# A change to a kernel

A Trainium2 kernel in raw Bass. Each change is traced through the code before it is run; then its result is given, and at the end why.

## The inputs

From the reference program:

~~~python
D_MODEL = 1024
BATCH = 1
SEQ = 128
DEPTH = 4
DEC_BATCH = 1
DEC_SEQ = 128
PAST_LEN = 128
GRID_W = 64
MIXER_KINDS = ('attn', 'mlstm', 'gla')
N_MIXERS = 3
EPS = 1e-6
ATT_HEADS = 16
ATT_KV_HEADS = 4
ATT_GROUP = ATT_HEADS // ATT_KV_HEADS
HEAD_DIM = D_MODEL // ATT_HEADS
WINDOW = 128
Q_BLOCK = 128
ROPE_BASE = 10000.0
MLSTM_HEADS = 8
MLSTM_DK = D_MODEL // MLSTM_HEADS
MLSTM_DV = 2 * D_MODEL // MLSTM_HEADS
MLSTM_CHUNK = 64
CONV_W = 3
GLA_HEADS = 4
GLA_DK = D_MODEL // 2 // GLA_HEADS
GLA_DV = D_MODEL // GLA_HEADS
GLA_GATE_RANK = 16
GLA_TAU = 16.0
GLA_CHUNK = 16
N_EXPERTS = 16
N_GROUPS = 4
EXPERTS_PER_GROUP = N_EXPERTS // N_GROUPS
TOP_K = 2
D_EXPERT = D_MODEL // 2
kernel_name = 'hybrid_dit_attn_mlstm_gla_moe_step'
~~~

The reference program's inputs, by name, type and shape:

~~~text
x_prompt: float32 [1, 128, 1024]
x_sample: float32 [1, 128, 1024]
cache_k_0: float32 [1, 128, 4, 64]
cache_v_0: float32 [1, 128, 4, 64]
state_mlstm_C_1: float32 [1, 2, 8, 256, 128]
state_mlstm_n_1: float32 [1, 2, 8, 128]
state_mlstm_m_1: float32 [1, 2, 8]
state_gla_S_2: float32 [1, 2, 4, 128, 256]
cache_k_3: float32 [1, 128, 4, 64]
cache_v_3: float32 [1, 128, 4, 64]
c: float32 [1, 1024]
c_ctx: float32 [1024]
w_mod: float32 [4, 1024, 6144]
b_mod: float32 [4, 6144]
norm1_g: float32 [4, 1024]
norm2_g: float32 [4, 1024]
final_g: float32 [1024]
router_w: float32 [1024, 16]
router_b: float32 [16]
moe_wg: float32 [4, 16, 1024, 512]
moe_wu: float32 [4, 16, 1024, 512]
moe_wd: float32 [4, 16, 512, 1024]
attn0_w_qkv: float32 [1024, 1536]
attn0_sink: float32 [16]
attn0_w_o: float32 [1024, 1024]
mlstm1_w_in: float32 [1024, 6176]
mlstm1_b_gates: float32 [32]
mlstm1_conv: float32 [3, 2048]
mlstm1_norm_g: float32 [2048]
mlstm1_w_out: float32 [2048, 1024]
gla2_w_in: float32 [1024, 3072]
gla2_w_a1: float32 [2, 1024, 16]
gla2_w_a2: float32 [2, 16, 512]
gla2_b_a: float32 [2, 512]
gla2_norm_g: float32 [1024]
gla2_w_out: float32 [1024, 1024]
attn3_w_qkv: float32 [1024, 1536]
attn3_sink: float32 [16]
attn3_w_o: float32 [1024, 1024]
~~~

## The kernel

This version passes the check below. Parts that the changes do not touch are left out, as marked.

~~~python
from contextlib import ExitStack
import numpy as np
import concourse.bass as bass
from concourse import mybir
F32 = mybir.dt.float32
I32 = mybir.dt.int32
BF16 = mybir.dt.bfloat16
ALU = mybir.AluOpType
ACT = mybir.ActivationFunctionType
AX = mybir.AxisListType
P = 128
D = 1024
T = 128
N2 = 2 * T
# ... lines 15 to 17 left out
HEADS, KV, HD = 16, 4, 64
# ... lines 19 to 21 left out
FE = 512
# ... lines 23 to 28 left out
def constants():
# ... lines 30 to 40 left out
    half, nf = HD // 2, HD // 4
    inv = 10000.0 ** (-np.arange(nf, dtype=np.float32) / np.float32(nf))
    f = i % HD
    pos = np.where(f[:, None] < half, (i // 64)[None, :], (i % 64)[None, :]).astype(np.float32)
# ... lines 45 to 48 left out
    for m in range(P):
        if m % half < nf:
# ... lines 51 to 148 left out
STEP = {name: (sem, i + 1) for sem, names in STEPS.items() for i, name in enumerate(names)}
def program(nc, I, O):
    with ExitStack() as ctx:
# ... lines 152 to 154 left out
        def S(name):
            name = STEP[name][0] if name in STEP else name
            if name not in sems:
                sems[name] = ctx.enter_context(nc.semaphore(name))
            return sems[name]
        PS = ctx.enter_context(nc.psum_tensor("PS", [P, 8, 512], F32))
# ... lines 161 to 203 left out
        def bank(b, lo=0, hi=512):
            return PS[:, b, lo:hi]
# ... lines 206 to 213 left out
        BANKS = ((4, 5), (6, 7))
# ... lines 215 to 219 left out
        SG = ar(4096, FE)
        HID = ar(4608, FE)
        HTS = ar(5120, FE // P, P)
# ... lines 223 to 289 left out
        def serial(eng):
            count = {}
            def run(ins, sem):
                sem = STEP[sem][0] if sem in STEP else sem
                ins.then_inc(S(sem), 1)
                count[sem] = count.get(sem, 0) + 1
                eng.wait_ge(S(sem), count[sem])
            return run
        def wait(eng, sem, v):
            if not isinstance(v, int) or v > 0:
                eng.wait_ge(S(sem), v)
# ... lines 301 to 314 left out
        def used(n):
            kind, l, c = CHUNKS[n]
            a = l // 3
            return {"mod": lambda: ("mod_rows", 12 * l + c + 1),
# ... lines 319 to 328 left out
                    "wd": lambda: ("down", 2 * (NPAIR * l + c % NPAIR) + 2)}[kind]()
# ... lines 330 to 359 left out
        def _(sp):
# ... lines 361 to 404 left out
            sp.wait_ge(S("down"), 2 * NPAIR * DEPTH)
# ... lines 406 to 448 left out
        def _(act):
            run = serial(act)
            A = nc.scalar.activation
            def load(dst, src, sem):
                act.dma_start(dst, src).then_inc(S(sem), 16)
# ... lines 454 to 544 left out
            def mlstm():
# ... lines 546 to 620 left out
                def root(half):
                    run(A(mRT[:, :, 4 * half:4 * half + 4], mSS[:, :, 4 * half:4 * half + 4], ACT.Sqrt, bias=c_("eps"), scale=1.0 / MDV), "l_root")
                def scaled(half):
                    act.wait_ge(S("l_rn"), half + 1)
                    for h in range(4 * half, 4 * half + 4):
# ... lines 626 to 662 left out
            def gla():
# ... lines 664 to 708 left out
                def root(half):
                    run(A(gRT[:, :, 2 * half:2 * half + 2], gSS[:, :, 2 * half:2 * half + 2], ACT.Sqrt, bias=c_("eps"), scale=1.0 / GDV), f"g_root{half}")
                def scaled(half):
                    after(act, f"g_rn{half}")
                    for s in range(2):
                        run(A(gZ[:, s, 2 * half], bank(2 * half, GDV * s, GDV * s + GDV), ACT.Copy, scale=gRN[:, s, 2 * half:2 * half + 1]), "g_za")
# ... lines 715 to 724 left out
            def moe(l):
# ... lines 726 to 734 left out
                def evac(dst, src, func, sem, value):
                    A(dst, src, func).then_inc(S(sem), 1)
                    act.wait_ge(S(sem), value)
# ... lines 738 to 740 left out
                def pair(n, par, more=True, first=False):
                    here = BANKS[par]
# ... lines 743 to 745 left out
                    evac(SG, bank(here[0]), ACT.Silu, "silu", n + 1)
                    if more:
                        wts(n + 1, 1 - par, here[1])
                    for j in range(2):
                        act.wait_ge(S("down"), 2 * n + j + 1)
                        evac(YS[:, 512 * j:512 * j + 512], bank(here[j]), ACT.Copy, "ys", 2 * n + j + 1)
# ... lines 752 to 763 left out
                with act.If(nx > 0):
                    with act.Fori(0, nx) as i:
                        act.wait_ge(S("x_t"), x_step(before, i, "x_up"))
                        evac(SG[:, 0:256], bank(6, 0, 256), ACT.Silu, "x_a", x_step(before, i, "x_silu"))
# ... lines 768 to 787 left out
        def _(pe):
            mm, tp = pe.matmul, pe.transpose
            def group(out, pairs, sem=None, first=True, final=True):
# ... lines 791 to 793 left out
                if sem:
                    ins.then_inc(S(sem), 1)
# ... lines 796 to 842 left out
            def attention(a, l):
# ... lines 844 to 854 left out
                def query(m, half):
                    w = landed(pe, POS["qkv", l, m // 4])
                    if half == 0 and m >= 2:
                        pe.wait_ge(S("a_rope"), 8 * a + m - 1)
                    for k in range(4 * half, 4 * half + 4):
                        ins = mm(bank(5 + m % 2, 0, N2), w[:, k, P * (m % 4):P * (m % 4) + P], H[:, k], start=(k == 0), stop=(k == KD - 1))
                    if half:
# ... lines 862 to 950 left out
            def out_proj(sem, base, n0, src, r, begun=0):
                for c in range(2):
                    w = landed(pe, n0 + c)
                    for m in range(4 * c, 4 * c + 4):
# ... lines 955 to 957 left out
                        group(bank(m % 4, 0, N2), list(zip(tile(w, m % 4), [src[:, k] for k in range(KD)]))[k0:], sem, first=(k0 == 0))
            def mlstm():
# ... lines 960 to 990 left out
                def columns():
                    rows = [mRM[0:40, 0, 0:T], mRM[0:40, 0, T:N2], mEM[0:40, 0:T], mEM[0:40, T:N2], mSC[0:40, T:N2], mROW[0:40, 2, 0:T]]
                    after(pe, "l_rowexp")
                    for i, row in enumerate(rows):
                        tp(bank(6, 40 * i, 40 * i + 40), row, ident[0:40, 0:40])
# ... lines 996 to 1071 left out
                def turn_z(half):
                    for u in range(4):
                        if half:
                            pe.wait_ge(S("l_hn"), 2 * u + 2)
                        h = 4 * half + u
# ... lines 1077 to 1123 left out
            def gla():
# ... lines 1125 to 1211 left out
                def turn_back(half):
                    pe.wait_ge(S("g_za"), 2 * half + 2)
                    pe.wait_ge(S("g_zv"), 2 * half + 2)
                    for h in (2 * half, 2 * half + 1):
# ... lines 1216 to 1219 left out
                turn_scores(0)
                turn_scores(1)
                s0 = landed(pe, POS["s0", 2, 0])
                pe.wait_ge(S("g_qxm"), 2)
                pe.wait_ge(S("g_s_sb"), 2)
                output(0)
                output(1)
                mod_cols(3)
                output(2)
                output(3)
                turn_back(0)
                state(2, 0)
                state(3, 1)
                pe.wait_ge(S("mod"), mod_done(3))
                turn_back(1)
                w = landed(pe, POS["gout", 2, 0])
                for r in range(2):
                    pe.wait_ge(S("g_on"), 4 * r + 4)
                    for m in ((2, 3, 0, 1), (0, 1, 2, 3))[r]:
                        if r == 0 and m == 0:
                            pe.wait_ge(S("g_s_sb"), 4)
                        ins = group(bank(m, 0, N2), [(w[:, k, P * m:P * m + P], gOG[:, k]) for k in range(4 * r, 4 * r + 4)], None, first=(r == 0), final=(r == 1))
                        if r:
                            ins.then_inc(S("g_y"), 1)
                w = landed(pe, POS["gout", 2, 1])
                for m in range(4):
                    pe.wait_ge(S("x"), KD * 5 + m + 1)
                    group(bank(m, 0, N2), zip(tile(w, m), [gOG[:, k] for k in range(KD)]), "g_y")
            def moe(l):
                n0 = POS["wg", l, 0]
                n = 2 * l + 1
                if l == 0:
                    pe.wait_ge(S("load_g"), 16 * 8)
                for k in range(KD):
                    h_ready(n, k)
                    for s in range(2):
                        ins = mm(bank(4 + s, 0, NE), H[:, k, T * s:T * s + T], RW[:, k], start=(k == 0), stop=(k == KD - 1))
                ins.then_inc(S("logit"), 1)
                for s in range(2):
                    for c in range(2):
                        for k in range(4 * c, 4 * c + 4):
                            ins = tp(bank(2 * s + c, P * (k % 4), P * (k % 4) + P), H[:, k, T * s:T * s + T], ident)
                        ins.then_inc(S("ht"), 1)
                warm(WARM[2])
                pe.wait_ge(S("routed"), l + 1)
                M = RT[:, 384:416].rearrange("p (s e) -> p s e", s=2)
                mm(bank(5, 0, NE), c_("lt"), M[:, 0], start=True, stop=True)
                mm(bank(5, NE, 2 * NE), c_("lt"), M[:, 1], start=True, stop=False)
                mm(bank(5, NE, 2 * NE), ones, M[:, 0], start=False, stop=True)
                mm(PS[0:1, 5, 32:48], ones[:, 0:1], M[:, 0], start=True, stop=False)
                mm(PS[0:1, 5, 32:48], ones[:, 0:1], M[:, 1], start=False, stop=True).then_inc(S("rank"), 1)
                pe.wait_ge(S("ht_sb"), 4 * (l + 1))
                def pick(out, rows, onehot, first, final):
                    return mm(out, rows, onehot, start=first, stop=final, skip_group_check=True)
                def gather(banks, sem):
                    for k in range(KD):
                        for s in range(2):
                            ins = pick(bank(banks[k // 4], P * (k % 4), P * (k % 4) + P), HT[:, s, P * k:P * k + P],
                                       PB[:, s].rearrange("p e t -> p (e t)"), s == 0, s == 1)
                        if k in (3, 7):
                            ins.then_inc(S(sem), 1)
                def turn_x(banks, par, sem):
                    for k in range(KD):
                        ins = tp(bank(banks[k // 4], P * (k % 4), P * (k % 4) + P), HT[:, par, P * k:P * k + P], ident)
                        if k in (3, 7):
                            ins.then_inc(S(sem), 1)
                def slot_id():
                    pe.wait_ge(S("onehot"), 2 * (l + 1))
                    for p in range(1, NPAIR):
                        for s in range(2):
                            ins = mm(bank(3, p, p + 1), OH[:, s, p].rearrange("t y n -> t (y n)"), TID[:, s:s + 1], start=(s == 0), stop=(s == 1))
                    ins.then_inc(S("slot_id"), 1)
                def turn_w(b, sem):
                    for s in range(2):
                        ins = tp(bank(b, T * s, T * s + T), WB[:, s].rearrange("p e t -> p (e t)"), ident)
                    ins.then_inc(S(sem), 1)
                def up(ws, b, sem, ready=None):
                    for k in range(KD):
                        if ready is not None and k == KD // 2:
                            pe.wait_ge(S("xg"), ready)
# ... lines 1300 to 1307 stand in the diff
                    for f in fs:
                        for e, w in enumerate(ws):
                            ins = mm(PS[64 * e:64 * e + 64, b, :], HTS[:, f, 64 * e:64 * e + 64], w[:, f, 512 * j:512 * j + 512], start=(f == 0), stop=(f == 3))
                    return ins
                def scatter(par, sem=None, first=False, ts=range(8)):
                    for t in ts:
                        ins = pick(bank(t // 2, N2 * (t % 2), N2 * (t % 2) + N2), YS[:, P * t:P * t + P], WTS[:, par, 0:N2],
                                   first and t % 2 == 0, True)
                        if sem and t % 2:
                            ins.then_inc(S(sem), 1)
                def pair(n, par, i, first=False, more=True):
                    here, there = BANKS[par], BANKS[1 - par]
                    pe.wait_ge(S("xg"), 2 * n + 1)
                    def turned_rows():
                        pe.wait_ge(S(f"slot_rows{1 - par}"), 8 * i + (48 * l + 8 if par else 64 * l + 16))
                        turn_x(there, 1 - par, "gather")
                    for g in range(2):
                        ws = [landed(pe, n0 + 6 * i + 2 * g + e) for e in range(2)]
                        up(ws, here[g], "up", 2 * n + 2 if g == 0 else None)
                        if first and g == 0:
                            slot_id()
                        if not first and g == 0:
                            if i == 1:
                                pe.wait_ge(S("idx"), l + 1)
                            pe.wait_ge(S("ys"), 2 * n)
# ... lines 1333 to 1340 stand in the diff
                        pe.wait_ge(S("pw"), 4 * n + (4 * l + 12))
                        turn_w(here[1], "turn_w")
                    pe.wait_ge(S("hts"), n + 1)
                    ws = [landed(pe, n0 + 6 * i + 4 + e) for e in range(2)]
                    down(ws, 0, here[0]).then_inc(S("down"), 1)
                    if more:
                        pe.wait_ge(S("wts"), n + 2)
                    down(ws, 1, here[1], (0, 1))
                    if first:
                        turned_rows()
                    down(ws, 1, here[1], (2, 3)).then_inc(S("down"), 1)
                q0 = NPAIR * l
                warm(WARM[3])
                pe.wait_ge(S("pw"), 36 * l + 4)
                gather(BANKS[1], "gather")
                pe.wait_ge(S("pw"), 36 * l + 8)
                turn_w(2, "turn_w")
                pair(q0, 0, 0, first=True)
                for i in range(1, NPAIR):
                    pair(q0 + i, i % 2, i, more=(i + 1 < NPAIR))
                pe.wait_ge(S("ys"), 2 * (q0 + 8))
                scatter(1, "scatter")
                pe.wait_ge(S("table"), l + 1)
                nx = pe.value_load(EXI[0:1, 16:17], min_val=0, max_val=8)
                before = pe.value_load(EXI[0:1, 17:18], min_val=1, max_val=64)
                with pe.If(nx > 0):
                    with pe.Fori(0, nx) as i:
                        pe.wait_ge(S("back"), 32 * (l + 1))
                        pe.wait_ge(S("x_v"), x_step(before, i, "x_pw"))
                        for k in range(KD):
                            for s in range(2):
                                ins = pick(bank(4, 64 * k, 64 * k + 64), HT[:, s, P * k:P * k + P], PB[:, s, 0], s == 0, s == 1)
                        ins.then_inc(S("x_t"), 1)
                        turn_w(5, "x_t")
                        pe.wait_ge(S("x_v"), x_step(before, i, "x_xg"))
                        for j, w in enumerate(("wg", "wu")):
                            pe.wait_ge(S(f"x_landed{j}"), 16 * before + 16 * i)
                            w = slot_view(w, SLOT[n0 + 39 + j])
                            for k in range(KD):
                                for y in range(2):
                                    ins = mm(PS[64 * y:64 * y + 64, 6 + j, 0:256], XG[:, k, 64 * y:64 * y + 64], w[:, k, 256 * y:256 * y + 256], start=(k == 0), stop=(k == KD - 1))
                            ins.then_inc(S("x_t"), 1)
                        pe.wait_ge(S("x_v"), x_step(before, i, "x_hid"))
                        for f in range(2):
                            ins = tp(bank(4, P * f, P * f + P), HID[:, P * f:P * f + P], ident)
                        ins.then_inc(S("x_t"), 1)
                        pe.wait_ge(S("x_v"), x_step(before, i, "x_hts"))
                        pe.wait_ge(S("x_landed2"), 16 * before + 16 * i)
                        wd = slot_view("wd", SLOT[n0 + 41])
                        for f in range(4):
                            for c in range(2):
                                ins = mm(PS[64 * c:64 * c + 64, 5, :], HTS[:, f % 2, 64 * (f // 2):64 * (f // 2) + 64], wd[:, f, 512 * c:512 * c + 512], start=(f == 0), stop=(f == 3))
                        ins.then_inc(S("x_down"), 1)
                        pe.wait_ge(S("scatter"), 4 * (l + 1))
                        pe.wait_ge(S("x_a"), x_step(before, i, "x_ys"))
                        for t in range(4):
                            for c in range(2):
                                ins = pick(bank(2 * c + t // 2, N2 * (t % 2), N2 * (t % 2) + N2), YS[64 * c:64 * c + 64, P * t:P * t + P], WTS[64 * c:64 * c + 64, 0, 0:N2], False, True)
                        ins.then_inc(S("x_scatter"), 1)
            pe.wait_ge(S("x"), 8)
            for c in range(4):
                if c == 2:
                    sumsq(0)
                mod_rows(0, c)
            mod_cols(0)
            for l in range(DEPTH):
                if l:
                    sumsq(2 * l)
                    warm(WARM[0])
                (lambda: attention(l // 3, l), mlstm, gla)[l % 3]()
                sumsq(2 * l + 1)
                warm(WARM[1])
                pe.wait_ge(S("x"), KD * (2 * l + 2))
                moe(l)
            for k in range(KD):
                pe.wait_ge(S("x"), KD * 2 * DEPTH + k + 1)
                for s in range(2):
                    ins = tp(bank(4 + 2 * s + k // 4, P * (k % 4), P * (k % 4) + P), X[:, k, T * s:T * s + T], ident)
                    if k % 4 == 3:
                        ins.then_inc(S("yT"), 1)
        @block.vector
        def _(v):
            run = serial(v)
            tt, ts, stt = v.tensor_tensor, v.tensor_scalar, v.scalar_tensor_tensor
            run(v.memset(PT, 0.0), "zero_rows")
            v.nop().then_inc(S("x_v"), 9)
            after(v, "prmT")
            run(v.tensor_copy(PRM[:, :], bank(4, 0, NPR)), "prm")
# ... lines 1429 to 1461 left out
            def residual(sem, base, l, vec, src, each=1):
                for m in range(KD):
                    v.wait_ge(S(sem), base + m // each + 1)
# ... lines 1465 to 1520 left out
            def mlstm():
# ... lines 1522 to 1604 left out
                def scale(half):
                    v.wait_ge(S("l_root"), half + 1)
                    run(v.reciprocal(mRN[:, :, 4 * half:4 * half + 4], mRT[:, :, 4 * half:4 * half + 4]), "l_rn")
                    for h in range(4 * half, 4 * half + 4):
                        run(ts(mZ[1][:, h], mZ[1][:, h], mRN[:, 1, h:h + 1], None, ALU.mult), "l_zs1")
                def gated(half):
                    for m in range(8 * half, 8 * half + 8):
# ... lines 1612 to 1634 left out
            def gla():
# ... lines 1636 to 1700 left out
                mods(3)
                def scaled(half):
                    h = 2 * half + 1
                    after(v, f"g_root{half}")
                    run(v.reciprocal(gRN[:, :, 2 * half:2 * half + 2], gRT[:, :, 2 * half:2 * half + 2]), f"g_rn{half}")
                    for s in range(2):
                        run(ts(gZ[:, s, h], bank(h, GDV * s, GDV * s + GDV), gRN[:, s, h:h + 1], None, ALU.mult), "g_zv")
                def gated(half):
                    for m in range(4 * half, 4 * half + 4):
                        v.wait_ge(S("g_zt"), m // 2 + 1)
                        run(stt(gOG[:, m], bank(4 + m // 2, N2 * (m % 2), N2 * (m % 2) + N2), prm("gg", 1, m), gR[:, m], ALU.mult, ALU.mult), "g_on")
                after(v, "g_gate")
                scaled(0)
                scaled(1)
                gated(0)
                gated(1)
                residual("g_y", 0, 2, 2, lambda m: bank(m % 4, 0, N2))
            def moe(l):
                def two(at, n=NE):
                    return RT[:, at:at + 2 * n].rearrange("p (s e) -> p s e", s=2)
                def flat(at, n):
                    return RT[:, at:at + n]
                def go(ins, sem="dve"):
                    run(ins, sem)
                sc, sel, M, cmb, rk = two(256), two(288), two(384), two(416), two(448)
                v.wait_ge(S("score"), l + 1)
                go(tt(sel, sc, mid(RB[:, :], 2), ALU.add))
                def beaten(at, src):
                    c = RT[:, at:at + 32 * src.shape[1]].rearrange("p (g i j) -> p g i j", g=src.shape[1], i=4)
                    rows, other = last(src, 4), src.unsqueeze(2).broadcast_to([P, src.shape[1], 4, 4])
                    first = c_("first").rearrange("p (i j) -> p i j", i=4).unsqueeze(1).broadcast_to([P, src.shape[1], 4, 4])
                    go(tt(c[:, :, :, 4:8], other, rows, ALU.is_equal))
                    go(tt(c[:, :, :, 0:4], other, rows, ALU.is_gt))
                    go(tt(c[:, :, :, 4:8], c[:, :, :, 4:8], first, ALU.mult))
                    return c
                g4 = RT[:, 288:320].rearrange("p (g e) -> p g e", e=EPG)
                n4, m4, v4 = [RT[:, at:at + 32].rearrange("p (g e) -> p g e", e=EPG) for at in (512, 544, 576)]
                go(v.tensor_reduce(n4, beaten(928, g4), AX.X, ALU.add))
                go(stt(v4, n4, 1.5, g4, ALU.is_lt, ALU.mult))
                go(ts(m4, n4, 1.5, None, ALU.is_lt))
                gs, ng = flat(608, 8).rearrange("p (s g) -> p s g", s=2), flat(616, 8).rearrange("p (s g) -> p s g", s=2)
                go(v.tensor_reduce(flat(608, 8), v4, AX.X, ALU.add))
                go(v.tensor_reduce(ng, beaten(1184, gs), AX.X, ALU.add))
                go(stt(RT[:, 384:416].rearrange("p (g e) -> p g e", e=EPG), last(flat(616, 8), EPG), 0.5, m4, ALU.is_lt, ALU.mult), "routed")
                go(tt(cmb, M, sc, ALU.mult))
                ws = flat(800, 2)
                go(v.tensor_reduce(ws, cmb, AX.X, ALU.add))
                go(v.reciprocal(ws, ws))
                go(tt(cmb, cmb, last(ws, NE), ALU.mult))
                v.wait_ge(S("rank"), l + 1)
                go(stt(rk, bank(5, 0, 2 * NE).rearrange("p (s e) -> p s e", s=2), 1.0, M, ALU.add, ALU.mult))
                cnt = RT[0:1, 804:820]
                go(v.tensor_copy(cnt, PS[0:1, 5, 32:48]))
                S1 = c_("slot1")
                def slots(e, s, y, lo, weighted):
                    r, c = [t[:, s, e:e + 1] if isinstance(e, int) else t[:, s, bass.ds(e, 1)] for t in (rk, cmb)]
                    if weighted:
                        return ts(WB[:, s, y], lo, r, c, ALU.is_equal, ALU.mult)
                    return ts(PB[:, s, y], lo, r, None, ALU.is_equal)
                def weights(p, n):
                    wait(v, "turn_w", n)
                    for j in range(4):
                        slots(p + NPAIR * (j // 2), j % 2, j // 2, S1[:, 0:SLOTS], True).then_inc(S("pw"), 1)
                    v.wait_ge(S("pw"), 4 * n + (4 * l + 8))
                def onehot(s):
                    e = rk[:, s].rearrange("t (y p) -> t p y", y=2)[:, 1:NPAIR]
                    at = S1[:, 0:SLOTS].unsqueeze(1).unsqueeze(1).broadcast_to([P, NPAIR - 1, 2, SLOTS])
                    go(tt(OH[:, s, 1:NPAIR], at, last(e, SLOTS), ALU.is_equal), "onehot")
                def copy(dst, src, sem, value):
                    v.tensor_copy(dst, src).then_inc(S(sem), 1)
                    v.wait_ge(S(sem), value)
                def by_k(hid):
                    return hid.rearrange("s (k q) -> s q k", k=FE // P)
                def row(x):
                    return x.rearrange("s (q k) -> s q k", k=FE // P)
                def xg(n, banks):
                    for j in range(2):
                        v.wait_ge(S("gather"), 2 * n + j + 1)
                        copy(XG[:, 4 * j:4 * j + 4], bank(banks[j]).rearrange("p (k t) -> p k t", k=4), "xg", 2 * n + j + 1)
                def pair(n, par, more=True):
# ... lines 1781 to 1788 stand in the diff
                        xg(n + 1, there)
                n0 = NPAIR * l
                for j in range(4):
                    slots(NPAIR * (j // 2), j % 2, j // 2, S1[:, 0:SLOTS], False).then_inc(S("pw"), 1)
                v.wait_ge(S("pw"), 36 * l + 4)
                weights(0, n0)
                xg(n0, BANKS[1])
                weights(1, n0 + 1)
                onehot(0)
                onehot(1)
                fl, cu = RT[0:1, 832:880], RT[0:1, 880:928]
                for b in range(3):
                    go(ts(RT[0:1, 832 + 16 * b:848 + 16 * b], cnt, 64.0 * (b + 1), None, ALU.is_gt), "dve")
                go(v.tensor_tensor_scan(cu, ones[0:1, 0:48], fl, 0.0, ALU.mult, ALU.add), "dve")
                go(tt(fl, fl, cu, ALU.mult), "dve")
                eq = RT[0:1, 1024:1408].rearrange("p (j i) -> p j i", j=8)
                ec = RT[0:1, 1408:1792].rearrange("p (j i) -> p j i", j=8)
                go(tt(eq, mid(fl, 8), last(c_("j1")[0:1], 48), ALU.is_equal), "dve")
                fx = RT[0:1, 1792:1816]
                for j, code in enumerate(("code_e", "code_b")):
                    go(tt(ec, eq, mid(c_(code)[0:1], 8), ALU.mult), "dve")
                    go(v.tensor_reduce(fx[:, 8 * j:8 * j + 8], ec, AX.X, ALU.add), "dve")
                go(v.tensor_copy(fx[:, 16:17], cu[:, 47:48]), "dve")
                cum = sm(632, 8)[0:1, 0:1]
                if l == 0:
                    go(v.memset(cum, 0.0), "dve")
                go(ts(fx[:, 17:18], cum, 1.0, None, ALU.add), "dve")
                go(tt(cum, cum, cu[:, 47:48], ALU.add), "dve")
                go(v.tensor_copy(EXI[0:1, 0:18], fx[:, 0:18]), "table")
                v.wait_ge(S("slot_id"), l + 1)
                idf = RT[:, 480:480 + NPAIR - 1]
                go(ts(idf, bank(3, 1, NPAIR), -1.0, 2.0 * P, ALU.mult, ALU.add))
                go(v.tensor_copy(IDX[:, 1:NPAIR], idf), "idx")
                pair(n0, 0)
                weights(2, n0 + 2)
                pair(n0 + 1, 1)
                weights(3, n0 + 3)
                with v.Fori(1, NPAIR // 2 - 1) as i:
                    pair(2 * i + n0, 0)
                    weights(2 * i + 2, 2 * i + (n0 + 2))
                    pair(2 * i + (n0 + 1), 1)
                    weights(2 * i + 3, 2 * i + (n0 + 3))
                pair(n0 + 6, 0)
                pair(n0 + 7, 1, False)
                nx = v.value_load(EXI[0:1, 16:17], min_val=0, max_val=8)
                before = v.value_load(EXI[0:1, 17:18], min_val=1, max_val=64)
                with v.If(nx > 0):
                    with v.Fori(0, nx) as i:
                        e = v.value_load(EXI[0:1, bass.ds(i, 1)], min_val=0, max_val=NE - 1)
                        lo = v.value_load(EXI[0:1, bass.ds(i + 8, 1)], min_val=64, max_val=192)
                        v.wait_ge(S("x_scatter"), before + i)
                        at = S1[:, bass.ds(lo, SLOTS)]
                        for j in range(4):
                            if j < 2:
                                ins = slots(e, j, 0, at, False)
                            else:
                                r, c = [t[:, j - 2, bass.ds(e, 1)] for t in (rk, cmb)]
                                ins = ts(WB[:, j - 2], mid(at, 2), r, c, ALU.is_equal, ALU.mult)
                            ins.then_inc(S("x_v"), 1)
                            v.wait_ge(S("x_v"), x_step(before, i, "x_p") + (j + 1))
                        v.wait_ge(S("x_t"), x_step(before, i, "x_gather"))
                        for j, (sem, count) in enumerate((("x_v", x_step(before, i, "x_wts")), ("x_v", x_step(before, i, "x_half")))):
                            copy(XG[:, 4 * j:4 * j + 4].rearrange("p k (y t) -> p k y t", y=2), bank(4, 256 * j, 256 * j + 256).rearrange("p (k t) -> p k t", k=4).unsqueeze(2).broadcast_to([P, 4, 2, 64]), sem, count)
                        v.wait_ge(S("x_t"), x_step(before, i, "x_turn_w"))
                        copy(WTS[:, 0, 0:N2], bank(5, 0, N2), "x_v", x_step(before, i, "x_xg"))
                        v.wait_ge(S("x_t"), x_step(before, i, "x_up2"))
                        v.wait_ge(S("x_a"), x_step(before, i, "x_silu"))
                        tt(HID[:, 0:256], SG[:, 0:256], bank(7, 0, 256), ALU.mult).then_inc(S("x_v"), 1)
                        v.wait_ge(S("x_v"), x_step(before, i, "x_hid"))
                        v.wait_ge(S("x_t"), x_step(before, i, "x_turn_h"))
                        copy(HTS[:, 0:2], bank(4, 0, 256).rearrange("p (f t) -> p f t", f=2), "x_v", x_step(before, i, "x_hts"))
                v.wait_ge(S("x_scatter"), before + nx)
                residual("scatter", 4 * l, l, 5, lambda m: bank(m // 2, N2 * (m % 2), N2 * (m % 2) + N2), each=2)
            for l in range(DEPTH):
                norm(2 * l, l, 0)
                wait(v, "back", 32 * l)
                (lambda: attention(l // 3, l), mlstm, gla)[l % 3]()
                norm(2 * l + 1, l, 3)
                moe(l)
            after(v, "y_sq3")
            run(tt(YSS[:, :, 0], YSS[:, :, 0], YSS[:, :, 1], ALU.add), "y_sum")
            after(v, "y_root")
# ... lines 1871 to 1890 left out
    I = {k[3:]: nc.dram_tensor(k, a.shape, F32, kind="ExternalInput").ap() for k, a in arrays.items()}
# ... lines 1892 to 1895 left out
~~~

## The check

Each version is built for the chip and then run in the instruction-level simulator with its race detector on. The run must end, and the outputs must be finite and agree with the reference within bounds. A version can fail by a data race, a semaphore race, a deadlock, NaN or inf, wrong values, a read of memory that it has not written, or a refusal by the build. The simulator fills memory that was never written with NaN and refuses most reads of bytes that still belong to an earlier tile.

## Change 1, to the kernel above

~~~diff
--- before.py
+++ after.py
@@ -1300,8 +1300,10 @@
                         for e, w in enumerate(ws):
                             ins = mm(PS[64 * e:64 * e + 64, b, :], XG[:, k, 64 * e:64 * e + 64], w[:, k], start=(k == 0), stop=(k == KD - 1))
                     ins.then_inc(S(sem), 1)
-                def turn_h(b, sem):
+                def turn_h(n, b, sem):
                     for f in range(4):
+                        if f % 2 == 0:
+                            pe.wait_ge(S("hid"), 2 * n + f // 2 + 1)
                         ins = tp(bank(b, P * f, P * f + P), HID[:, P * f:P * f + P], ident)
                     ins.then_inc(S(sem), 1)
                 def down(ws, j, b, fs=range(4)):
@@ -1333,8 +1335,7 @@
                             scatter(1 - par, first=(i == 1), ts=range(6))
                     if more and not first:
                         turned_rows()
-                    pe.wait_ge(S("hid"), n + 1)
-                    turn_h(here[0], "turn_h")
+                    turn_h(n, here[0], "turn_h")
                     if not first:
                         scatter(1 - par, first=(i == 1), ts=range(6, 8))
                     if more:
@@ -1781,8 +1782,10 @@
                     here, there = BANKS[par], BANKS[1 - par]
                     v.wait_ge(S("up"), 2 * n + 2)
                     v.wait_ge(S("silu"), n + 1)
-                    tt(by_k(HID), row(SG), row(bank(here[1])), ALU.mult).then_inc(S("hid"), 1)
-                    v.wait_ge(S("hid"), n + 1)
+                    for j in range(2):
+                        half = [t[:, :, 2 * j:2 * j + 2] for t in (by_k(HID), row(SG), row(bank(here[1])))]
+                        tt(*half, ALU.mult).then_inc(S("hid"), 1)
+                    v.wait_ge(S("hid"), 2 * n + 2)
                     v.wait_ge(S("turn_h"), n + 1)
                     copy(HTS, bank(here[0]).rearrange("p (f t) -> p f t", f=4), "hts", n + 1)
                     if more:
~~~

### Trace

1. The diff, hunk by hunk.
 - PE `turn_h` gains an argument `n` and waits on `hid` before f=0 and f=2; it reads HID and writes one PSUM bank.
 - PE `pair` drops `pe.wait_ge(S("hid"), n + 1)` and passes `n`.
 - DVE `pair` splits the gating product into two instructions, each adding 1 to `hid`, and ends with a wait for `2 * n + 2`. These touch HID, SG and bank `here[1]`.

2. Which HID columns does each half write? `by_k` turns `s (k q)` into `s q k` with k=4 and q=128, so k indexes a 128-column block.
 - Slice 0:2 (j=0) writes blocks 0 and 1, columns 0..255. Slice 2:4 (j=1) writes columns 256..511.
 - `tp(..., HID[:, P * f:P * f + P], ident)` reads block f. f=0 and f=1 read 0..255, and f=2 and f=3 read 256..511.
 - The thresholds `2 * n + f // 2 + 1` give 2n+1 for f=0 and 2n+2 for f=2. f=1 and f=3 follow those waits on the same queue.
 - Each transposed block therefore has a producer already counted.

3. Do the inputs still match the outputs? `row` maps `s (q k)` to `s q k`, so SG and the bank are read at 4q+k for k in {0,1}, then {2,3}.
 - HID column 128k+q receives SG[4q+k] times bank[4q+k] for every (k,q), as the single instruction did. The two halves cover 256+256 = 512 columns, once each.
 - All three operands have shape [128,128,2]. Their inner strides are 128 for HID and 1 for SG and the bank; their middle strides are 1 and 4.
 - The partition stays in dim 0, so no partition step is hidden in a later dim. The only PSUM input is the bank; SG is in SBUF, so the one-PSUM-input limit holds. The values are unchanged.

4. Counts, run by hand. The earlier pairs leave `hid` at 2n.
 - Layer 0, pair n=0: the count starts at 0. PE needs 1 for f=0 and 2 for f=2. DVE waits for 2.
 - n=1 (par 1): it starts at 2, PE needs 3 and 4, and DVE waits for 4.
 - Middle, in `v.Fori(1, NPAIR // 2 - 1)`: `pair(2 * i + n0, 0)` and `weights(2 * i + 2, ...)` show NPAIR=8, with `pair(n0 + 6, 0)` next. At l=1, i=2, n = 4+8 = 12: it starts at 24, PE needs 25 and 26, DVE waits for 26. PE passes the Python integer q0+4 = 12, the same pair.
 - Last: n = 24+7 = 31. It starts at 62, PE needs 63 and 64, DVE waits for 64.
 - `2 * n + 2` on a loop value is the same expression already used for `up`. Every trip issues both increments, so no threshold is missed.

5. Can a wrong increment meet the 2n+1 wait? Both come from DVE, whose queue is strict FIFO by the Trainium skill's PSUM page. DVE itself waited for `hid` 2n in pair n-1 before starting pair n. The extras path counts its product on `x_v`, not on `hid`. The (2n+1)th increment can only be the j=0 half of pair n.

6. Two DVE products now sit back to back without a wait. Does the second depend on the first?
 - j=1 reads SG and `here[1]`, and writes HID 256..511. j=0 writes HID 0..255. There is no read-after-write and no shared output byte.
 - The following copy reads `here[0]`, after `turn_h` n+1. This adjacency needs no semaphore.

7. The new overlap is PE transposing f=0 and f=1 into `here[0]` while DVE still runs j=1. Is it a bank conflict?
 - For par 0 the banks are (4,5). PE writes bank 4, DVE reads bank 5. For par 1 they are 6 and 7.
 - The skill's collision rule is per bank × quadrant, and the banks differ.
 - The former reader of `here[0]` is ACT's Silu. DVE waits `silu` n+1 before j=0, so `hid` 2n+1 carries that order to PE.
 - In SBUF, PE reads columns 0..255 while DVE writes 256..511, which is disjoint even by bounding range.

8. Can PE overwrite `here[1]` before j=1 has read it? The first later writer is `turn_w(here[1], "turn_w")`, which follows `turn_h` in program order. By then the f=2 wait has required 2n+2, so j=1 has completed. `scatter(1 - par, ..., ts=range(6, 8))` goes to bank 3 and also follows. That closes the bank.

9. The write-after-read on HID: pair n+1's j=0 writes columns that PE read in pair n. DVE waited `turn_h` n+1 in pair n. That increment sits on the f=3 transpose, and the Trainium skill's TensorE page has matmuls complete in program order, so all four reads are over. The extras product writes HID only after that as well.

10. The write-after-read on SG: could ACT's Silu for pair n+1 overwrite SG during j=1 of pair n?
 - In pair n ACT waits `down` 2n+1 before the first YS evacuation. PE issues that `down` only after `hts` n+1.
 - DVE's HTS copy comes after `v.wait_ge(S("hid"), 2 * n + 2)`. The chain orders both halves before the next Silu.
 - ACT's lines 743 to 745 are left out. A `hid` wait there with an old count would be met early, but the printed chain orders SG without it.

11. Deadlock. PE stops at f=2 until j=1 finishes. Between the two products DVE has no wait, and its inputs (`up` 2n+2 and `silu` n+1) precede PE's `turn_h`. DVE then waits for `turn_h` n+1, which PE raises after f=3. No cycle forms. At n=0, with `first` true, `slot_id` is issued after the first `up`, as before, and does not wait on `hid`.

12. Callers and remaining users of the name. The printed code calls `turn_h` only in PE's `pair`, now with three arguments. The extras path transposes HID directly under `x_v`. Users of `hid` in left-out lines, for example on SP or in `used`, cannot be settled; the printed releases run on `mod_rows` and `down`. Nothing printed keeps the old count.

13. Weighing. The counts, slices, banks and buffer reuse close on every trip traced. The riskiest new access is PE's transpose of HID 0..255 into `here[0]` during DVE's second half. It is closed by `pe.wait_ge(S("hid"), 2 * n + f // 2 + 1)` together with the separate banks and disjoint columns. What remains is a possible stale `hid` consumer in omitted lines. The forecast is that the version passes.

Verdict before the run: it passes the check (chance of passing: 92 in 100).

### Result

The version passed the check. It also gave the right result on a Trainium2 chip.

## Why change 1 passed

A near version failed with a data race:

~~~text
PsumBankConflict: PSUM bank conflict (core 0): DVE READ(PS) and the earlier PE WRITE(PS) both use PSUM bank 4, partitions 0-31, and nothing orders them: the earlier instruction is PE instruction #610 and engine DVE is only synchronized with PE instructions through #608.
Prior Instruction I-4123 :  PE Matmult out=[dt.float32@PS_set+2432:[[4096, 128], [1, 128]]] in=[dt.float32@consts_set:[[1595, 128], [1, 128]], dt.float32@arena_set+4992:[[17800, 128], [1, 128]]] start_tensor_calc=True stop_tensor_calc=True is_transpose=True tile_size=(128, 128) tile_position=(0, 0)  update:S[turn_h]++1
[cut]
~~~

From that version to this one:

~~~diff
--- before.py
+++ after.py
@@ -1306,6 +1306,5 @@
                             pe.wait_ge(S("hid"), 2 * n + f // 2 + 1)
                         ins = tp(bank(b, P * f, P * f + P), HID[:, P * f:P * f + P], ident)
-                        if f % 2:
-                            ins.then_inc(S(sem), 1)
+                    ins.then_inc(S(sem), 1)
                 def down(ws, j, b, fs=range(4)):
                     for f in fs:
@@ -1343,9 +1342,7 @@
                         pe.wait_ge(S("pw"), 4 * n + (4 * l + 12))
                         turn_w(here[1], "turn_w")
-                    pe.wait_ge(S("hts"), 2 * n + 1)
+                    pe.wait_ge(S("hts"), n + 1)
                     ws = [landed(pe, n0 + 6 * i + 4 + e) for e in range(2)]
-                    down(ws, 0, here[0], (0, 1))
-                    pe.wait_ge(S("hts"), 2 * n + 2)
-                    down(ws, 0, here[0], (2, 3)).then_inc(S("down"), 1)
+                    down(ws, 0, here[0]).then_inc(S("down"), 1)
                     if more:
                         pe.wait_ge(S("wts"), n + 2)
@@ -1789,7 +1786,7 @@
                         half = [t[:, :, 2 * j:2 * j + 2] for t in (by_k(HID), row(SG), row(bank(here[1])))]
                         tt(*half, ALU.mult).then_inc(S("hid"), 1)
-                    for j in range(2):
-                        v.wait_ge(S("turn_h"), 2 * n + j + 1)
-                        copy(HTS[:, 2 * j:2 * j + 2], bank(here[0], N2 * j, N2 * j + N2).rearrange("p (f t) -> p f t", f=2), "hts", 2 * n + j + 1)
+                    v.wait_ge(S("hid"), 2 * n + 2)
+                    v.wait_ge(S("turn_h"), n + 1)
+                    copy(HTS, bank(here[0]).rearrange("p (f t) -> p f t", f=4), "hts", n + 1)
                     if more:
                         xg(n + 1, there)
~~~

The change lets TensorE start transposing while VectorE is still multiplying. During that overlap TensorE writes `here[0]` and VectorE reads `here[1]`, which are banks 4 and 5 or banks 6 and 7. HID is split at column 256, and `pe.wait_ge(S("hid"), 2 * n + f // 2 + 1)` guards each half.

The place that could break most easily is the return path. All four transposes land in one bank, and VectorE then reads that bank. Here `ins.then_inc(S(sem), 1)` stands after the loop, on f=3, and VectorE copies only after `v.wait_ge(S("turn_h"), n + 1)`. The bank is then quiet.

The near version incremented under `if f % 2:` and copied `bank(here[0], N2 * j, N2 * j + N2)` after each half. Its message shows the outcome. PE #610 writes PS+2432, which is 2048 + 384, so bank 4 at f=3. It reads arena+4992, which is 4608 + 384, the same block of HID. DVE was ordered only through #608, likely the f=1 transpose. The first copy reads other columns of bank 4, but disjoint columns do not help: the PSUM skill page makes bank × quadrant the unit of collision, and the message names bank 4, partitions 0-31.

The trace in hindsight. Steps 7 and 9 decided it: separate banks during the new overlap, and the single `turn_h` increment on f=3. Step 6 places the copy after `turn_h` n+1, though no step states that this also keeps VectorE out of the bank during f=2 and f=3.

Step 8 is false for the last pair of a layer: "The first later writer is `turn_w(here[1], "turn_w")`". With `more` false that call is skipped, and the next writer of `here[1]` is `down(ws, 1, here[1], (0, 1))`. It follows the f=2 wait, so the bank stays safe.

Steps 10 and 12 left doubts about a `hid` consumer in omitted lines. The pass shows that none breaks the checked run.

To carry over. When a producer-consumer handoff through PSUM is split into halves, check by bank and quadrant whether the consumer of the first half runs while TensorE still writes the second; disjoint columns of one bank are not enough, while disjoint SBUF columns with a counted wait are.
